# A change to a kernel

A Trainium2 kernel in raw Bass. Each change is traced through the code before it is run; then its result is given, and at the end why.

## The inputs

From the reference program:

~~~python
D_MODEL = 1024
BATCH = 1
SEQ = 512
DEPTH = 2
GRID_W = 64
CTX_LEN = 256
F32 = jnp.float32
EPS = 1e-6
NEG = -1e30
N_MOD = 9
FFN_RESIDUAL = 0.5
D_FF = 256 * math.ceil(8 * D_MODEL / 3 / 256)
HEAD_DIM = 64
A_Q_HEADS = D_MODEL // (2 * HEAD_DIM)
A_KV_HEADS = max(1, A_Q_HEADS // 4)
WINDOW = 128
BLOCK = 128
ROPE_BASE = 10000.0
R_DIM = 64
R_HEADS = D_MODEL // (2 * R_DIM)
R_CHUNK = 128
R_MIN_EXP = 5.0
A_Q_W = A_Q_HEADS * HEAD_DIM
A_KV_W = A_KV_HEADS * HEAD_DIM
R_W = R_HEADS * R_DIM
Q_WIDTHS = (A_Q_W, R_W, R_W)
KV_WIDTHS = (A_KV_W, A_KV_W, R_W, R_W)
Q_SIDE = sum(Q_WIDTHS)
IN_W = Q_SIDE + sum(KV_WIDTHS)
MIX_W = A_Q_W + R_W
HY_EMB = 33
HY_ORDER = 64
HY_SHORT = 3
HY_MAX_DECAY = math.log(1e-2) / 0.3
HY_MIN_DECAY = math.log(1e-2) / 1.5
N_EVEN = (DEPTH + 1) // 2
N_ODD = DEPTH // 2
kernel_name = 'hybrid_swa_retention_hyena_prefix_dit'
_drawn_inputs = setup_inputs
def setup_inputs(seed: int = 0) -> dict:
    key = jax.random.key(seed)
    ks = iter(jax.random.split(key, 32))
    D = D_MODEL
    def nrm(shape, s):
        return jax.random.normal(next(ks), shape, F32) * s
    expo = jnp.arange(R_HEADS, dtype=F32) + R_MIN_EXP
    decay0 = jnp.log(2.0 ** expo - 1.0)
    return {
        'x': nrm((BATCH, SEQ, D), 1.0),
        'c': nrm((BATCH, D), 1.0),
        'ctx': nrm((BATCH, CTX_LEN, D), 1.0),
        'c_ctx': nrm((D,), 1.0),
        'w_mod': nrm((DEPTH, D, N_MOD * D), 0.5 * D ** -0.5),
        'b_mod': nrm((DEPTH, N_MOD * D), 0.02),
        'norm_pre': 1.0 + nrm((DEPTH, 3, D), 0.02),
        'norm_post': 1.0 + nrm((DEPTH, 3, D), 0.02),
        'ffn_gate': nrm((DEPTH, 2, D, D_FF), D ** -0.5),
        'ffn_up': nrm((DEPTH, 2, D, D_FF), D ** -0.5),
        'ffn_down': nrm((DEPTH, 2, D_FF, D), D_FF ** -0.5),
        'mix_w_in': nrm((N_EVEN, D, IN_W), D ** -0.5),
        'attn_sink': nrm((N_EVEN, A_Q_HEADS), 0.5),
        'ret_decay': decay0 + nrm((N_EVEN, 2, R_HEADS), 0.1),
        'mix_w_out': nrm((N_EVEN, MIX_W, D), MIX_W ** -0.5),
        'hy_w_in': nrm((N_ODD, D, 3 * D), D ** -0.5),
        'hy_b_in': nrm((N_ODD, 3 * D), 0.02),
        'hy_short_w': nrm((N_ODD, HY_SHORT, 3 * D), HY_SHORT ** -0.5),
        'hy_short_b': nrm((N_ODD, 3 * D), 0.02),
        'hy_f0': nrm((N_ODD, HY_EMB, HY_ORDER), HY_EMB ** -0.5),
        'hy_fb0': nrm((N_ODD, HY_ORDER), 0.1),
        'hy_f1': nrm((N_ODD, HY_ORDER, HY_ORDER), HY_ORDER ** -0.5),
        'hy_fb1': nrm((N_ODD, HY_ORDER), 0.1),
        'hy_f2': nrm((N_ODD, HY_ORDER, HY_ORDER), HY_ORDER ** -0.5),
        'hy_fb2': nrm((N_ODD, HY_ORDER), 0.1),
        'hy_f3': nrm((N_ODD, HY_ORDER, 2 * D), 0.05 * HY_ORDER ** -0.5),
        'hy_freq': 1.0 + nrm((N_ODD, HY_ORDER), 0.02),
        'hy_bias': nrm((N_ODD, D), 1.0),
        'hy_w_out': nrm((N_ODD, D, D), D ** -0.5),
    }
def setup_inputs(seed=0):
    import zlib
    import numpy as np
    out = dict(_drawn_inputs(seed))
    spreads = {}
    factors = {'norm_pre': 3.172,
     'norm_post': 5.307,
     'attn_sink': 64.0,
     'hy_b_in': 6.024,
     'hy_short_b': 5.597,
     'hy_fb0': 4.56,
     'hy_fb1': 4.791,
     'hy_fb2': 2.941,
     'hy_freq': 8.0}
    for name, (base, spread) in spreads.items():
        noise = np.random.default_rng([zlib.crc32(name.encode()), seed]).standard_normal(out[name].shape)
        drawn = base * np.exp(spread * noise) if base else spread * noise
        out[name] = jnp.asarray(drawn.astype(out[name].dtype))
    for name, factor in factors.items():
        out[name] = (out[name] * factor).astype(out[name].dtype)
    return out
~~~

## The kernel

This version passes the check below. Parts that the changes do not touch are left out, as marked.

~~~python
from contextlib import ExitStack
import math
import numpy as np
import concourse.bass as bass
from concourse import mybir
F32 = mybir.dt.float32
F32R = mybir.dt.float32r
ALU = mybir.AluOpType
ACT = mybir.ActivationFunctionType
AX = mybir.AxisListType
P = 128
D = 1024
KT = D // P
SEQ = 512
CTX = 256
ALL = SEQ + CTX
# ... lines 17 to 19 left out
HEAD = 64
HEADS = 8
EPS = 1e-6
NEG = -1e30
QK_SCALE = HEAD ** -0.5
RING = 4
# ... lines 26 to 28 left out
G_LOW = -2 * P
G_W = 11 * P
HB = 256
POS_TILES = 8
HID = 64
# ... lines 34 to 36 left out
NMOD = 9
SHIFT, SCALE, GATE = range(3)
AK, AV, AQ, RV, RK, RQ, RG = [12], [13], [0, 1, 2, 3], [18, 19, 20, 21], [14, 15, 16, 17], [4, 5, 6, 7], [8, 9, 10, 11]
ORDER = RG[:1] + RQ + RG[1:] + RK + RV + AV + AK + AQ
WITH_CTX = AK + AV + RV + RK
ROTATED = [t for t in ORDER if t in AK + AQ + RK + RQ]
VALUES = RV + AV
# ... lines 44 to 65 stand in the diff
    body(0, False)
    if unrolled:
        for i in range(1, n - 1):
            body(i, False)
    elif n > 2:
# ... lines 71 to 78 left out
def build(nc, io):
# ... lines 80 to 108 left out
        return next(s.cols for _, s in stages if s.first <= b < s.first + s.blocks)
    with ExitStack() as ctx:
        def sb(name, shape, dt=F32):
            return ctx.enter_context(nc.sbuf_tensor(name, shape, dt))
        def sem(name):
            return ctx.enter_context(nc.semaphore(name))
        with ExitStack() as r:
            taper = r.enter_context(nc.sbuf_tensor("taper", [P, 4, 2, 512], F32))
            pos = r.enter_context(nc.sbuf_tensor("pos", [P, 512], F32))
            hid_w = r.enter_context(nc.sbuf_tensor("hid_w", [P, 3, P], F32))
            hid = r.enter_context(nc.sbuf_tensor("hid", [P, 512], F32))
            hid_arg_t = r.enter_context(nc.sbuf_tensor("hid_arg_t", [P, 512], F32))
            turns = r.enter_context(nc.sbuf_tensor("turns", [P, 512], F32))
        with ExitStack() as r:
            h_hi = r.enter_context(nc.sbuf_tensor("h_hi", [P, KT, SEQ], F32R))
            h_lo = r.enter_context(nc.sbuf_tensor("h_lo", [P, KT, SEQ], F32R))
        filt = sb("filt", [P, 3, 4, 512])
# ... lines 126 to 133 stand in the diff
        b_mod = sb("b_mod", [P, 2, NMOD, KT])
        g_pre = sb("g_pre", [P, 2, 3, KT])
        g_post = sb("g_post", [P, 2, 3, KT])
        c_cols = sb("c_cols", [P, KT, 2])
        c_silu = sb("c_silu", [P, KT, 32])
        ident = sb("ident", [P, P])
        ones = sb("ones", [P, P])
        eps = sb("eps", [P, 1])
        prod = sb("prod", [P, 2, SEQ])
        square = sb("square", [P, 2, SEQ])
        sumsq = sb("sumsq", [P, SEQ])
        rms = sb("rms", [P, 4])
        rinv = sb("rinv", [P, 4])
        full = sb("full", [P, 2, SEQ])
# ... lines 148 to 150 left out
        head_ones = sb("head_ones", [P, P])
        fb = sb("fb", [P, 4])
        sink = sb("sink", [P, HEADS])
        ret = sb("ret", [P, 2 * HEADS])
        log_decay = sb("log_decay", [P, 2 * HEADS])
        ls = sb("ls", [P, 6, 2 * HEADS])
        stats = sb("stats", [P, 2, 8])
# ... lines 158 to 164 left out
        def rb(name, shape, dt=F32):
            return scopes[-1].enter_context(nc.sbuf_tensor(name, shape, dt))
        with region():
# ... lines 168 to 171 left out
            silu = square
# ... lines 173 to 175 left out
        with region():
            rv = rb("rv", [P, ALL // P, 512])
            rk = rb("rk", [P, 4, ALL])
# ... lines 179 to 186 stand in the diff
                hc_lo = rb("hc_lo", [P, KT, CTX], F32R)
                rope = rb("rope", [P, 2, SEQ])
                rg = rb("rg", [P, 4, SEQ])
            with region():
# ... lines 191 to 200 stand in the diff
            made = rb("made", [P, 3, 4, 512])
            taps1 = rb("taps1", [P, POS_TILES, 512])
            f3 = rb("f3", [P, D])
# ... lines 204 to 220 left out
        psum = ctx.enter_context(nc.psum_tensor("psum", [P, 8, 512], F32))
        DOWN_BANK, STAT, RBC, MODP, MODT = (4, 3), 4, 5, 6, 7
# ... lines 223 to 228 left out
        mod_used, mod_row_ready, mod_turned, mod_ready = map(
            sem, ("mod_used", "mod_row_ready", "mod_turned", "mod_ready"))
# ... lines 231 to 239 left out
        side_loaded, padded, dve_step = sem("side_loaded"), sem("padded"), sem("dve_step")
# ... lines 241 to 243 left out
        probs_turned, probs_t_ready, pv_done = map(sem, ("probs_turned", "probs_t_ready", "pv_done"))
        att_hi_ready, att_out_ready, ret_hi_ready, ret_out_ready = map(
            sem, ("att_hi_ready", "att_out_ready", "ret_hi_ready", "ret_out_ready"))
        ls_in, ls_exp = sem("ls_in"), sem("ls_exp")
# ... lines 248 to 254 stand in the diff
        taper_landed = [sem(f"taper_landed{i}") for i in range(4)]
        part_sum, odd_ready, filt_ready = map(sem, ("part_sum", "odd_ready", "filt_ready"))
        odd_part = raw[:, 2:4, :].rearrange("p b (a c) -> p (b a) c", c=512)
# ... lines 258 to 262 left out
        osq_ready, osum_ready, orms_ready, oval_ready = map(sem, ("osq_ready", "osum_ready", "orms_ready", "oval_ready"))
        def products(eng, step_sem, step, c, i, part, t0, t1, done, before):
            def flat(v):
# ... lines 266 to 277 left out
            def make(n):
                nonlocal step
                eng.tensor_tensor(terms[n], pairs[n][0], pairs[n][1], ALU.mult).then_inc(step_sem, 1)
                step += 1
                made[n] = step
            def add(n, last=False):
# ... lines 284 to 300 left out
        def _(sp):
# ... lines 302 to 306 left out
            for q in range(PAIRS):
                if q >= 4:
                    sp.wait_ge(taps_ready, 2 * (q - 3))
                sp.dma_start(taper[:, q % 4], io["decay"][q]).then_inc(taper_landed[q % 4], 16)
# ... lines 311 to 357 left out
        def _(pe):
# ... lines 359 to 599 left out
                        norm_spread(CTX, CTX_RBC, ctx_wide)
                after(ORDER[-1])
            def attention_retention():
# ... lines 603 to 609 stand in the diff
                    q = aq[:, h // 2, n * P:n * P + P]
                    if u >= 2:
                        pe.wait_ge(probs_t_ready, u - 1)
                    a = 2 * (u % 2)
                    pe.matmul(psum[:, a, 0:(hi - lo) * P], q, k[:, lo * P:hi * P], start=True, stop=True)
                    pe.matmul(psum[:, a + 1, 0:CTX], q, k[:, SEQ:ALL], start=True, stop=True).then_inc(scores_ready, 1)
                def turn(u):
                    a, w = 2 * (u % 2), window(u)[4] // P
                    pe.wait_ge(probs_ready, u + 1)
                    for t in range(w):
# ... lines 620 to 658 stand in the diff
                    for i in items_of(s):
                        if i < ITEMS:
                            ret_score(i)
                        if i >= LAG:
# ... lines 663 to 670 stand in the diff
                for d in range(s.blocks):
                    b = s.first + d
                    pe.wait_ge(lo_split, RING + b + 1)
                    pe.wait_ge(result_read, at["p"] + 1)
                    for k in range(KT):
# ... lines 676 to 683 left out
            project(mix_out, lambda k: pe.wait_ge(att_out_ready, k + 1) if k < 4 else pe.wait_ge(ret_out_ready, k - 3))
# ... lines 685 to 687 left out
            def hyena():
                norm(SEQ, KT)
                at["h"] += KT
                def turn(d):
                    pe.wait_ge(u_t_ready, d + 1)
                    if d >= 2:
                        pe.wait_ge(u_ready, d - 1)
                    for t in range(4):
                        ins = pe.transpose(psum[:, 6 + d % 2, t * P:t * P + P], u_t[:, d, t * P:t * P + P], ident[:, :])
                    ins.then_inc(u_turned, 1)
# ... lines 698 to 740 left out
        def _(act):
            at = {"p": 0, "f": 0, "norm": 0, "xr": 0, "pre": 0, "stat": 0}
            def split_hi(b0, i, cols):
# ... lines 744 to 746 left out
                act.activation(w_hi[:, slot, 0:cols], raw[:, slot, 0:cols], ACT.Copy).then_inc(hi_split, 1)
# ... lines 748 to 755 left out
            def copy_odd(n):
# ... lines 757 to 759 left out
                act.activation(odd_part[:, n % 4, :], psum[:, 2 * (n % 2) + 1, :], ACT.Copy).then_inc(odd_ready, 1)
            def gate_up(s, T, beside=lambda i, j: None):
                b0, p0, f0 = s.first, at["p"], at["f"]
                def step(i, last):
                    for j in range(2):
                        ahead(s, i, 2 * j + 2, last)
                        ahead(s, i, 2 * j + 3, last)
                        bank = (p0 + 2 * j) % 4
                        act.wait_ge(block_done, RING + b0 + 4 * i + 2 * j + 1)
                        act.activation(silu[:, j, 0:T], psum[:, bank, 0:T], ACT.Silu).then_inc(silu_ready, 1)
                        act.wait_ge(result_read, BANKS + p0 + 4 * i + 2 * j + 2)
                        act.activation(act_hi[:, bass.ds(2 * i + j, 1), 0:T], prod[:, j:j + 1, 0:T],
                                       ACT.Copy).then_inc(act_hi_ready, 1)
# ... lines 773 to 802 left out
            def norm(T, added=False, bank=STAT):
# ... lines 804 to 809 left out
                act.activation(rms[:, 0:T // P], psum[:, bank, 0:T // P], ACT.Sqrt, bias=eps[:, 0:1],
                               scale=1.0 / D).then_inc(rms_ready, 1)
# ... lines 812 to 817 left out
            def adaln_tile(T, layer, i, who, hi, d):
# ... lines 819 to 822 left out
                act.activation(full[:, d % 2, 0:T], prod[:, d % 2, 0:T], ACT.Identity,
                               bias=mod[:, layer, 3 * i, who, d:d + 1],
                               scale=gain_in[:, layer, i, who, d:d + 1]).then_inc(full_ready, 1)
# ... lines 826 to 866 left out
            for dst, src in ((ident, "ident"), (b_mod, "b_mod"), (g_pre, "g_pre"), (g_post, "g_post"), (rot, "rot"),
                             (head_ones, "head_ones"), (sink, "sink"), (ret, "ret")):
                act.dma_start(dst[:], io[src]).then_inc(loaded, 16)
# ... lines 870 to 898 left out
            def mixer_in():
# ... lines 900 to 906 left out
                def ctx_in(tiles):
                    for d in tiles:
                        act.wait_ge(norm_ready, c0 + d + 1)
                        act.activation(y[:, d, CTX:SEQ], y[:, d, 0:CTX], ACT.Identity, bias=mod[:, 0, 3, 1, d:d + 1],
                                       scale=gain_in[:, 0, 1, 1, d:d + 1]).then_inc(full_ready, 1)
                        act.wait_ge(full_ready, c0 + d + 1)
                        act.activation(hc_hi[:, d, :], y[:, d, CTX:SEQ], ACT.Copy).then_inc(h_hi_ready, 1)
# ... lines 914 to 922 left out
                def turned():
                    nonlocal values
                    act.wait_ge(v_turned, values + 1)
                    dst = rv[:, :, values * P:values * P + P] if values < len(RV) else av
                    act.activation(dst[:, 0:4, :], psum[:, 6, :].rearrange("p (t c) -> p t c", t=4), ACT.Copy)
                    act.activation(dst[:, 4:6, :], psum[:, 7, 0:CTX].rearrange("p (t c) -> p t c", t=2),
                                   ACT.Copy).then_inc(v_ready, 1)
                    values += 1
                for n, tile in enumerate(ORDER):
                    b = mix_in.first + n
                    split_ahead(b)
                    if tile == RV[1]:
                        act.wait_ge(ls_in, 1)
                        act.activation(ls[:, 1, :], ls[:, 0, :], ACT.Exp, scale=-1.0).then_inc(ls_exp, 1)
                    if n and ORDER[n - 1] in VALUES:
                        turned()
                    if tile in ROTATED:
# ... lines 940 to 942 left out
                        act.activation(full[:, rotated % 2, :], psum[:, p % 4, :], ACT.Copy).then_inc(z_copied, 1)
# ... lines 944 to 952 left out
            def attention_retention():
                def exps(u):
                    w, i = window(u)[4], u % 2
# ... lines 956 to 962 stand in the diff
                    act.wait_ge(rsum_ready, u + 1)
                    act.activation(probs[:, i, 0:w], probs[:, i, 0:w], ACT.Copy, scale=stats[:, i, 5:6]).then_inc(probs_ready, 1)
# ... lines 965 to 994 stand in the diff
                    act.activation(h_hi[:, 4 + t, :], full[:, 0, :], ACT.Copy).then_inc(ret_hi_ready, 1)
# ... lines 996 to 1001 stand in the diff
                    if s >= 10 and (s - 10) % 8 == 0 and s <= UNITS + 2:
                        att_out((s - 10) // 8)
                    if 1 <= s <= UNITS:
                        normalize(s - 1)
                    if s < UNITS:
                        exps(s)
# ... lines 1008 to 1017 stand in the diff
                n0, p0 = KT * at["norm"], at["p"]
                warm_root()
                for d in range(KT):
# ... lines 1021 to 1023 left out
                    act.activation(square[:, d % 2, :], y[:, d, :], ACT.Square).then_inc(square_ready, 1)
# ... lines 1025 to 1031 left out
            ffn(ffns[2], SEQ, 0, 2, 0, x, True)
            ffn(ffns[3], SEQ, 1, 0, 0, x, True)
            def hyena():
# ... lines 1035 to 1041 stand in the diff
                                   ACT.Copy).then_inc(u_ready, 1)
                for n in range(24):
                    b = hy_in.first + n
                    if n < 22:
                        split_ahead(b)
                    d, kind = divmod(n, 3)
# ... lines 1048 to 1051 left out
                    act.activation(zp[:, n % 2, 1:SEQ + 1], psum[:, at["p"] % 4, :], ACT.Identity,
                                   bias=hy_cols[:, 0, col:col + 1]).then_inc(z_ready, 1)
# ... lines 1054 to 1057 left out
                    dst = x0[:, d, :] if kind == 2 else short[:, kind, :]
                    act.activation(dst, zp[:, n % 2, 1:SEQ + 1], ACT.Identity, bias=hy_cols[:, 4, col:col + 1],
                                   scale=hy_cols[:, 2, col:col + 1]).then_inc(mid_ready, 1)
# ... lines 1061 to 1063 left out
                for c in range(2):
                    if c:
                        act.wait_ge(lo_split, RING + hy_out.first)
                    for k in range(8):
                        act.wait_ge(uf_sum, 8 * c + k + 1)
                        act.activation(u_f[c][:, k // 4, k % 4, :], psum[:, k % 4, :], ACT.Copy).then_inc(uf_ready, 1)
                for d in range(KT):
# ... lines 1071 to 1076 left out
                    act.activation(h_hi[:, d, :], u_t[:, d, :], ACT.Copy).then_inc(g_hi_ready, 1)
# ... lines 1078 to 1084 left out
        def _(dve):
            at = {"p": 0, "f": 0, "norm": 0, "xr": 0, "pre": 0, "group": 0, "step": 0, "z": 3}
            dve.memset(ones[:, :], 1.0).then_inc(zeroed, 1)
            dve.memset(eps[:, :], EPS).then_inc(zeroed, 1)
# ... lines 1089 to 1102 left out
            def mod_copy(g):
                dve.wait_ge(mod_used, RING + 8 * g + 8)
                dve.tensor_copy(mod_row[:, :], psum[:, MODP, 0:256]).then_inc(mod_row_ready, 1)
            def mod_finish(g, layer, v):
                dve.wait_ge(mod_turned, g + 1)
                turned = psum[:, MODT, 0:256].rearrange("p (h j c) -> p c j h", h=2, j=4)
                for who in range(2):
                    dst = mod[:, layer, bass.ds(v, 1), who, :].rearrange("p o (j h) -> p (o j) h", h=2)
                    bias = b_mod[:, layer, bass.ds(v, 1), :].rearrange("p o (j h) -> p (o j) h", h=2)
                    ins = dve.tensor_tensor(dst, turned[:, who], bias, ALU.add)
                ins.then_inc(mod_ready, 1)
            def make_taps(some):
                for n in some:
                    q, half = divmod(n, 2)
# ... lines 1117 to 1119 left out
                    dve.tensor_tensor(taps[c][:, 4 * half + t, :], psum[:, 2 * (q % 2) + half, :], taper[:, q % 4, half, :],
                                      ALU.mult).then_inc(taps_ready, 1)
# ... lines 1122 to 1162 left out
            def gate_up(s, T, beside=lambda i, j: None):
                b0, p0, f0, g0 = s.first, at["p"], at["f"], at["group"]
                def step(i, last):
                    for j in range(2):
# ... lines 1167 to 1170 left out
                        bank = (p0 + 2 * j + 1) % 4
# ... lines 1172 to 1345 left out
            def seq(ins):
                ins.then_inc(dve_step, 1)
                at["step"] += 1
                dve.wait_ge(dve_step, at["step"])
# ... lines 1350 to 1403 left out
            def mixer_in():
# ... lines 1405 to 1414 left out
                def ctx_in(tiles):
                    for d in tiles:
                        dve.tensor_tensor(y[:, d, 0:CTX], cx[:, d, :], psum[:, CTX_RBC, 0:CTX], ALU.mult).then_inc(norm_ready, 1)
# ... lines 1418 to 1422 left out
                def beside(n):
# ... lines 1424 to 1430 left out
                    elif n == 6:
                        dve.wait_ge(rbc_ready, at["norm"])
                        ctx_in(range(KT))
                    elif n == 7:
                        ctx_in_lo(range(KT))
                def rotate(bank, tile):
                    nonlocal rotated
# ... lines 1438 to 1457 stand in the diff
                                src, dst = slice(HEAD * g, HEAD * g + HEAD), slice(HEAD * half, HEAD * half + HEAD)
                                ins = dve.tensor_tensor(ak[dst, 2 * g + half, 0:SEQ], prod[src, r, :], square[src, r, :], ALU.add)
                    ins.then_inc(roped, 1)
                    rotated += 1
                for n, tile in enumerate(ORDER):
# ... lines 1463 to 1467 left out
                    bank = at["p"] % 4
                    if tile in VALUES:
# ... lines 1470 to 1472 left out
                        dve.tensor_copy(sumsq[:, :], psum[:, bank, :]).then_inc(result_read, 1)
                        dve.tensor_copy(prod[:, 1, 0:CTX], psum[:, (bank + 1) % 4, 0:CTX]).then_inc(result_read, 1)
# ... lines 1475 to 1478 left out
                    elif tile in RG:
                        ins = dve.tensor_copy(rg[:, tile - RG[0], :], psum[:, bank, :])
                        ins.then_inc(result_read, 1)
                        at["p"] += 1
                    elif tile in WITH_CTX:
                        ctx_bank = (bank + 1) % 4
# ... lines 1485 to 1491 stand in the diff
                                    ins = dve.tensor_copy(ak[dst, 2 * g + half, SEQ:ALL], psum[src, ctx_bank, 0:CTX])
                            seq(ins)
                        rotate(bank, tile)
                        dve.sem_inc(result_read, 1)
                        at["p"] += 1
                    else:
                        rotate(bank, tile)
# ... lines 1499 to 1503 left out
            def attention_retention():
                dve.wait_ge(side_loaded, 32)
                def take(u):
                    h, n, lo, hi, w = window(u)
# ... lines 1508 to 1514 left out
                    dve.tensor_scalar(stats[:, i, 1:2], stats[:, i, 0:1], sink[:, h:h + 1], -1.0, ALU.max,
                                      ALU.mult).then_inc(scores_read, 1)
                def normalize(u):
                    w, i = window(u)[4], u % 2
                    dve.wait_ge(exp_ready, u + 1)
                    seq(dve.tensor_tensor(stats[:, i, 4:5], stats[:, i, 2:3], stats[:, i, 3:4], ALU.add))
                    dve.reciprocal(stats[:, i, 5:6], stats[:, i, 4:5]).then_inc(rsum_ready, 1)
                def att_out(t):
                    dve.wait_ge(att_hi_ready, t + 1)
# ... lines 1524 to 1547 stand in the diff
                    dve.reciprocal(full[:, 0, part], full[:, 1, part]).then_inc(dve_step, 1)
                    at["step"] += 1
                def finish(t):
                    dve.wait_ge(dve_step, at["step"])
                    seq(dve.tensor_tensor(prod[:, 0, :], prod[:, 0, :], full[:, 0, :], ALU.mult))
                    dve.tensor_tensor(full[:, 0, :], prod[:, 0, :], silu_g[:, t, :], ALU.mult).then_inc(oval_ready, 1)
                def ret_out(t):
                    dve.wait_ge(ret_hi_ready, t + 1)
                    dve.tensor_tensor(h_lo[:, 4 + t, :], full[:, 0, :], h_hi[:, 4 + t, :].bitcast(F32),
# ... lines 1557 to 1562 stand in the diff
                    if 1 <= s <= UNITS:
                        normalize(s - 1)
                    if s < UNITS:
                        take(s)
                    if s - INVERTED - 3 in PAIR_END:
                        ret_out(PAIR_END.index(s - INVERTED - 3))
                    for i in items_of(s):
                        if i < ITEMS:
# ... lines 1571 to 1576 left out
            def project(s):
                n0, b0 = KT * at["norm"], s.first
                seq(dve.memset(sumsq[:, :], 0.0))
                for d in range(KT):
# ... lines 1581 to 1588 left out
                    dve.tensor_tensor(sumsq[:, :], sumsq[:, :], square[:, d % 2, :], ALU.add).then_inc(square_used, 1)
# ... lines 1590 to 1601 left out
            def hyena():
# ... lines 1603 to 1607 left out
                for n in range(24):
# ... lines 1609 to 1613 left out
                    dst = x0[:, d, :] if kind == 2 else short[:, kind, :]
                    dve.wait_ge(mid_ready, n + 1)
                    dve.scalar_tensor_tensor(dst, zp[:, n % 2, 0:SEQ], hy_cols[:, 1, col:col + 1], dst, ALU.mult, ALU.add).then_inc(result_read, 1)
                    at["p"] += 1
                    dve.wait_ge(result_read, BANKS + at["p"])
                    dve.scalar_tensor_tensor(dst, zp[:, n % 2, 2:SEQ + 2], hy_cols[:, 3, col:col + 1], dst, ALU.mult, ALU.add).then_inc(conv_done, 1)
                    if kind == 1:
                        dve.wait_ge(conv_done, n + 1)
                        dve.tensor_tensor(u_t[:, d, :], short[:, 0, :], short[:, 1, :], ALU.mult).then_inc(u_t_ready, 1)
                def gate(n):
# ... lines 1624 to 1628 left out
                    dve.tensor_tensor(u_t[:, n, :], square[:, n % 2, :], x0[:, n, :], ALU.mult).then_inc(g_ready, 1)
# ... lines 1630 to 1651 left out
        def _(pool):
            def load_mods(layer):
                with pool.Fori(0, NMOD) as v:
                    for k in range(KT):
# ... lines 1656 to 1663 stand in the diff
            pool.wait_ge(roped, len(RQ) + len(RK))
            pool.dma_start(rope[:], io["rope"][:, 0:2]).then_inc(rope_landed, 16)
# ... lines 1666 to 1680 stand in the diff
            pool.wait_ge(block_done, RING + hy_in.first)
            pool.wait_ge(x_ready, 40)
            pool.dma_start(hy_cols[:, 0, :], io["hy_b_in"]).then_inc(side_loaded, 16)
# ... lines 1684 to 1686 left out
            pool.memset(zp[:], 0.0).then_inc(padded, 1)
# ... lines 1688 to 1699 left out
def constants():
    t = {}
    t["ident"] = np.eye(P, dtype=np.float32)
    half = HEAD // 2
# ... lines 1704 to 1726 left out
    dist = np.arange(G_W)[None] + G_LOW - 3 * P - np.arange(P)[:, None]
# ... lines 1728 to 1743 left out
    for half in range(2):
        t["pos"][HID * half:HID * half + EMB] = emb[:, order[half]]
    lo, hi = math.log(1e-2) / 1.5, math.log(1e-2) / 0.3
    deltas = np.abs(np.linspace(lo, hi, D, dtype=np.float32))
    decay = np.exp(-tt[:, None] * deltas[None]).astype(np.float32)[order].reshape(2, 4, P, 2, 512)
# ... lines 1749 to 1753 left out
    fwd = np.concatenate([np.cos(n * th), -np.sin(n * th)], 1)
# ... lines 1755 to 1798 left out
    for half in range(2):
# ... lines 1800 to 1818 left out
~~~

## The check

Each version is built for the chip and then run in the instruction-level simulator with its race detector on. The run must end, and the outputs must be finite and agree with the reference within bounds. A version can fail by a data race, a semaphore race, a deadlock, NaN or inf, wrong values, a read of memory that it has not written, or a refusal by the build. The simulator fills memory that was never written with NaN and refuses most reads of bytes that still belong to an earlier tile.

## Change 1, to the kernel above

~~~diff
--- before.py
+++ after.py
@@ -44,22 +44,21 @@
 FIRST_CTX = ORDER.index(RK[0])
 KEY_TILES = ALL // P
 UNITS = HEADS * (SEQ // P)
-ITEMS = HEADS * KEY_TILES
+ITEMS = HEADS // 2 * KEY_TILES
 ZERO = 3 * P - G_LOW
-LAG = 2
-PAIR_ITEMS = 2 * KEY_TILES
+LAG = 1
+ITEM_STEPS = UNITS - 4
 def items_of(s):
-    return range(min(ITEMS + LAG, ITEMS * s // UNITS), min(ITEMS + LAG, ITEMS * (s + 1) // UNITS))
+    return range(min(ITEMS + LAG, ITEMS * s // ITEM_STEPS), min(ITEMS + LAG, ITEMS * (s + 1) // ITEM_STEPS))
 def step_of(item):
     return next(s for s in range(2 * UNITS) if item in items_of(s))
-PAIR_END = [step_of(PAIR_ITEMS * (t + 1) - 1 + LAG) for t in range(HEADS // 2)]
-TABLE_AT = [step_of(KEY_TILES * h + 3) for h in range(HEADS)]
+PAIR_END = [step_of(KEY_TILES * (t + 1) - 1 + LAG) for t in range(HEADS // 2)]
+TABLE_AT = [step_of(KEY_TILES * t + 4) for t in range(HEADS // 2)]
 INVERTED = 3
 MIX_STEPS = PAIR_END[-1] + INVERTED + 4
-def sums_before(s):
-    return sum(end + 1 < s for end in PAIR_END)
 def window(u):
-    h, n = divmod(u, SEQ // P)
+    t, n, a = u // 8, u // 2 % 4, u % 2
+    h = 2 * t + a
     lo, hi = max(n - 1, 0), min(n + 2, SEQ // P)
     return h, n, lo, hi, (hi - lo) * P + CTX
 def stepped(eng, n, body, unrolled=False):
@@ -126,8 +125,13 @@
         term = sb("term", [P, 2, 1024])
         x = sb("x", [P, KT, SEQ])
         raw = sb("raw", [P, RING, 1024])
-        w_hi = sb("w_hi", [P, RING, 1024], F32R)
-        w_lo = sb("w_lo", [P, RING, 1024], F32R)
+        with ExitStack() as r:
+            w_hi = r.enter_context(nc.sbuf_tensor("w_hi", [P, RING, 1024], F32R))
+        spare_hi = sb("spare_hi", [P, RING, 1024])
+        with ExitStack() as r:
+            w_lo = r.enter_context(nc.sbuf_tensor("w_lo", [P, RING, 1024], F32R))
+        spare_lo = sb("spare_lo", [P, RING, 1024])
+        idle_hi, idle_lo = (v[:, 0:2, :].rearrange("p b c -> p (b c)") for v in (spare_hi, spare_lo))
         mod = sb("mod", [P, 2, NMOD, 2, KT])
         gain_in = sb("gain_in", [P, 2, 3, 2, KT])
         gain_out = sb("gain_out", [P, 2, 3, 2, KT])
@@ -179,8 +183,8 @@
             aq = rb("aq", [P, 4, SEQ])
             ak = rb("ak", [P, 4, ALL])
             with region():
-                rb("inner", [P, 28 * 256])
-                rq = rb("rq", [P, HEADS, SEQ])
+                rb("inner", [P, 32 * 256])
+                rq = rb("rq", [P, 4, SEQ])
                 av = rb("av", [P, ALL // P, P])
             with region():
                 hc_hi = rb("hc_hi", [P, KT, CTX], F32R)
@@ -191,10 +195,10 @@
                 mask = rb("mask", [P, MASK_W])
                 dist = rb("dist", [P, G_W])
                 probs = rb("probs", [P, 2, 640])
-                probs_t = rb("probs_t", [P, 2, 640])
-                corner = rb("corner", [P, P])
-                decay = rb("decay", [P, G_W])
-                decay_ctx = rb("decay_ctx", [P, 2, SEQ])
+                probs_t = rb("probs_t", [P, 4, 640])
+                corner = rb("corner", [P, 2, P])
+                decay_ctx = rb("decay_ctx", [P, 2, 2, SEQ])
+                decay = [idle_hi[:, 0:G_W], idle_lo[:, 0:G_W]]
         with region():
             rb("kept", [P, KT, CTX])
             taps0 = rb("taps0", [P, POS_TILES, 512])
@@ -248,7 +252,7 @@
         arg_ready, decay_exp = sem("arg_ready"), sem("decay_exp")
         ret_scores, att_ready, ret_done = sem("ret_scores"), sem("att_ready"), sem("ret_done")
         table_ready, rsum_ready = sem("table_ready"), sem("rsum_ready")
-        weighed = [square[:, 0, :], square[:, 1, :], sumsq[:, :]]
+        weighed = [square[:, 0, :], square[:, 1, :], sumsq[:, :], idle_hi[:, G_W:G_W + SEQ]]
         silu_g = term[:].rearrange("p a (b c) -> p (a b) c", c=SEQ)
         hid_landed, hid_sum, hid_arg, hid_ready = map(sem, ("hid_landed", "hid_sum", "hid_arg", "hid_ready"))
         f3_landed, dft_landed, taps_sum, taps_ready = map(sem, ("f3_landed", "dft_landed", "taps_sum", "taps_ready"))
@@ -603,7 +607,6 @@
                 pe.wait_ge(roped, len(ROTATED))
                 pe.wait_ge(v_ready, len(VALUES))
                 pe.wait_ge(result_read, at["p"] + BANKS)
-                ring = []
                 def score(u):
                     h, n, lo, hi, _ = window(u)
                     k = ak[:, 2 * (h // 4) + h % 2, :]
@@ -620,39 +623,39 @@
                         ins = pe.transpose(psum[:, a + t // 4, t % 4 * P:t % 4 * P + P], probs[:, u % 2, t * P:t * P + P],
                                            ident[:, :])
                     ins.then_inc(probs_turned, 1)
-                def pv(u):
-                    h, n, lo, hi, _ = window(u)
+                def pv(p):
+                    h, n, lo, hi, _ = window(2 * p)
                     keys = list(range(lo, hi)) + [4, 5]
-                    r0 = HEAD * (h % 2)
-                    pe.wait_ge(probs_t_ready, u + 1)
-                    if u % 8 == 0 and u:
-                        pe.wait_ge(att_out_ready, u // 8)
+                    g = HEAD * (h // 4)
+                    pe.wait_ge(probs_t_ready, 2 * p + 2)
+                    if p % 4 == 0 and p:
+                        pe.wait_ge(att_out_ready, p // 4)
                     for t, key in enumerate(keys):
-                        ins = pe.matmul(psum[r0:r0 + HEAD, 4, n * P:n * P + P],
-                                        av[:, key, HEAD * (h // 4):HEAD * (h // 4) + HEAD], probs_t[:, u % 2, t * P:t * P + P],
-                                        start=(t == 0), stop=(t == len(keys) - 1))
-                    ins.then_inc(pv_done, 1)
-                def ring_bank():
-                    if len(ring) >= 2:
-                        pe.wait_ge(*ring[-2])
-                    return 5 + len(ring) % 2
+                        for a in range(2):
+                            ins = pe.matmul(psum[HEAD * a:HEAD * a + HEAD, 4, n * P:n * P + P], av[:, key, g:g + HEAD],
+                                            probs_t[:, (2 * p + a) % 4, t * P:t * P + P],
+                                            start=(t == 0), stop=(t == len(keys) - 1))
+                            if t == len(keys) - 1:
+                                ins.then_inc(pv_done, 1)
                 def ret_score(i):
-                    h, j = divmod(i, KEY_TILES)
-                    pe.matmul(psum[:, ring_bank(), :], rk[:, h // 2, j * P:j * P + P], rq[:, h, :],
-                              start=True, stop=True).then_inc(ret_scores, 1)
-                    ring.append((att_ready, i + 1))
+                    t, j = divmod(i, KEY_TILES)
+                    pe.wait_ge(att_ready, 2 * i)
+                    for a in range(2):
+                        rows = slice(HEAD * a, HEAD * a + HEAD)
+                        pe.matmul(psum[:, 5 + a, :], rk[rows, t, j * P:j * P + P], rq[rows, t, :],
+                                  start=True, stop=True).then_inc(ret_scores, 1)
                 def ret_value(i):
-                    h, j = divmod(i, KEY_TILES)
-                    r0 = HEAD * (h % 2)
-                    pe.wait_ge(att_ready, i + 1)
-                    if i and i % PAIR_ITEMS == 0:
-                        pe.wait_ge(osq_ready, i // PAIR_ITEMS)
-                    pe.matmul(psum[r0:r0 + HEAD, 7, :], rv[:, j, h * HEAD:h * HEAD + HEAD], weighed[i % 3],
-                              start=(j == 0), stop=(j == KEY_TILES - 1)).then_inc(ret_done, 1)
+                    t, j = divmod(i, KEY_TILES)
+                    pe.wait_ge(att_ready, 2 * i + 2)
+                    if t and j == 0:
+                        pe.wait_ge(orms_ready, t)
+                    for a in range(2):
+                        h = 2 * t + a
+                        pe.matmul(psum[HEAD * a:HEAD * a + HEAD, 7, :], rv[:, j, h * HEAD:h * HEAD + HEAD],
+                                  weighed[2 * (i % 2) + a], start=(j == 0), stop=(j == KEY_TILES - 1)).then_inc(ret_done, 1)
                 def sums(t):
                     pe.wait_ge(osq_ready, t + 1)
-                    pe.matmul(psum[:, ring_bank(), :], head_ones[:, :], full[:, 0, :], start=True, stop=True).then_inc(osum_ready, 1)
-                    ring.append((orms_ready, t + 1))
+                    pe.matmul(psum[:, 7, :], head_ones[:, :], full[:, 0, :], start=True, stop=True).then_inc(osum_ready, 1)
                 for s in range(MIX_STEPS):
                     if s < UNITS:
                         score(s)
@@ -663,8 +666,8 @@
                             ret_value(i - LAG)
                     if 1 <= s <= UNITS:
                         turn(s - 1)
-                    if 2 <= s <= UNITS + 1:
-                        pv(s - 2)
+                    if s % 2 and 3 <= s <= UNITS + 1:
+                        pv((s - 3) // 2)
                     if s - 1 in PAIR_END:
                         sums(PAIR_END.index(s - 1))
             def project(s, ready):
@@ -956,7 +959,7 @@
                     act.wait_ge(scores_read, u + 1)
                     act.activation(probs[:, i, 0:w], probs[:, i, 0:w], ACT.Exp, bias=stats[:, i, 1:2],
                                    accum_out=stats[:, i, 2:3])
-                    act.activation(stats[:, i, 3:4], sink[:, u // 4:u // 4 + 1], ACT.Exp,
+                    act.activation(stats[:, i, 3:4], sink[:, window(u)[0]:window(u)[0] + 1], ACT.Exp,
                                    bias=stats[:, i, 1:2]).then_inc(exp_ready, 1)
                 def normalize(u):
                     w, i = window(u)[4], u % 2
@@ -965,30 +968,32 @@
                 def copy_out(u):
                     a, w = 2 * (u % 2), window(u)[4]
                     act.wait_ge(probs_turned, u + 1)
-                    if u >= 2:
-                        act.wait_ge(pv_done, u - 1)
+                    if u >= 4:
+                        act.wait_ge(pv_done, 2 * (u // 2 - 1))
                     flat = psum[:, a:a + 2, :].rearrange("p b c -> p (b c)")
-                    act.activation(probs_t[:, u % 2, 0:w], flat[:, 0:w], ACT.Copy).then_inc(probs_t_ready, 1)
+                    act.activation(probs_t[:, u % 4, 0:w], flat[:, 0:w], ACT.Copy).then_inc(probs_t_ready, 1)
                 def att_out(t):
                     act.wait_ge(pv_done, 8 * t + 8)
                     act.activation(h_hi[:, t, :], psum[:, 4, :], ACT.Copy).then_inc(att_hi_ready, 1)
                 def table(h):
+                    t, a = divmod(h, 2)
                     act.wait_ge(arg_ready, h + 1)
-                    if h:
-                        act.wait_ge(att_ready, KEY_TILES * (h - 1) + 4)
-                        act.wait_ge(table_ready, 2 * h)
-                    act.activation(decay[:, 0:ZERO], dist[:, 0:ZERO], ACT.Exp, scale=log_decay[:, HEADS + h:HEADS + h + 1])
-                    act.activation(decay[:, ZERO + P:G_W], dist[:, ZERO + P:G_W], ACT.Exp, scale=log_decay[:, h:h + 1])
-                    act.activation(decay[:, ZERO:ZERO + P], corner[:, :], ACT.Exp).then_inc(decay_exp, 1)
+                    if t:
+                        act.wait_ge(att_ready, 2 * KEY_TILES * (t - 1) + 8)
+                        act.wait_ge(table_ready, 4 * t)
+                    d = decay[a]
+                    act.activation(d[:, 0:ZERO], dist[:, 0:ZERO], ACT.Exp, scale=log_decay[:, HEADS + h:HEADS + h + 1])
+                    act.activation(d[:, ZERO + P:G_W], dist[:, ZERO + P:G_W], ACT.Exp, scale=log_decay[:, h:h + 1])
+                    act.activation(d[:, ZERO:ZERO + P], corner[:, a, :], ACT.Exp).then_inc(decay_exp, 1)
                 def squares(t):
-                    act.wait_ge(ret_done, PAIR_ITEMS * (t + 1))
+                    act.wait_ge(ret_done, 2 * KEY_TILES * (t + 1))
                     if t:
                         act.wait_ge(ret_out_ready, t)
                     act.activation(prod[:, 0, :], psum[:, 7, :], ACT.Copy)
                     act.activation(full[:, 0, :], psum[:, 7, :], ACT.Square).then_inc(osq_ready, 1)
-                def root(t, bank):
+                def root(t):
                     act.wait_ge(osum_ready, t + 1)
-                    act.activation(full[:, 1, :], psum[:, bank, :], ACT.Sqrt, bias=eps[:, 0:1],
+                    act.activation(full[:, 1, :], psum[:, 7, :], ACT.Sqrt, bias=eps[:, 0:1],
                                    scale=1.0 / HEAD).then_inc(orms_ready, 1)
                 def ret_out(t):
                     act.wait_ge(oval_ready, t + 1)
@@ -996,6 +1001,7 @@
                 act.wait_ge(side_loaded, 32)
                 act.wait_ge(gate_ready, 2)
                 table(0)
+                table(1)
                 for s in range(MIX_STEPS):
                     if s in PAIR_END:
                         squares(PAIR_END.index(s))
@@ -1008,10 +1014,10 @@
                     if 1 <= s <= UNITS:
                         copy_out(s - 1)
                     if s in TABLE_AT[:-1]:
-                        table(TABLE_AT.index(s) + 1)
+                        for a in range(2):
+                            table(2 * TABLE_AT.index(s) + 2 + a)
                     if s - 1 in PAIR_END:
-                        t = PAIR_END.index(s - 1)
-                        root(t, 5 + (min(ITEMS, items_of(s).stop) + t) % 2)
+                        root(PAIR_END.index(s - 1))
                     if s - INVERTED - 2 in PAIR_END:
                         ret_out(PAIR_END.index(s - INVERTED - 2))
             def project(s):
@@ -1035,7 +1041,7 @@
                 norm(SEQ)
                 adaln_in(SEQ, 1, 1, 0, h_hi)
                 act.wait_ge(side_loaded, 16 * 6)
-                act.wait_ge(padded, 3)
+                act.wait_ge(padded, 2)
                 def turned(d):
                     act.wait_ge(u_turned, d + 1)
                     act.activation(u[:, :, d * P:d * P + P], psum[:, 6 + d % 2, :].rearrange("p (t c) -> p t c", t=4),
@@ -1438,20 +1444,15 @@
                     r = rotated % 2
                     if tile in RQ[:1] + AK:
                         dve.wait_ge(rope_landed, 16 if tile == RQ[0] else 32)
-                    if tile == RQ[0]:
-                        dve.wait_ge(padded, 1)
                     dve.wait_ge(rot_ready, rotated + 1)
                     dve.tensor_tensor(prod[:, r, :], psum[:, bank, :], rope[:, 0, :], ALU.mult).then_inc(result_read, 1)
                     seq(dve.tensor_tensor(square[:, r, :], psum[:, 4 + r, :], rope[:, 1, :], ALU.mult))
                     at["p"] += 1
                     dve.wait_ge(result_read, BANKS + at["p"])
-                    if tile in AQ or tile in RK:
-                        dst = aq[:, tile, :] if tile in AQ else rk[:, tile - RK[0], 0:SEQ]
+                    if tile not in AK:
+                        dst = (aq[:, tile, :] if tile in AQ else rk[:, tile - RK[0], 0:SEQ] if tile in RK else
+                               rq[:, tile - RQ[0], :])
                         ins = dve.tensor_tensor(dst, prod[:, r, :], square[:, r, :], ALU.add)
-                    elif tile in RQ:
-                        for half in range(2):
-                            rows = slice(HEAD * half, HEAD * half + HEAD)
-                            ins = dve.tensor_tensor(rq[rows, 2 * (tile - RQ[0]) + half, :], prod[rows, r, :], square[rows, r, :], ALU.add)
                     else:
                         for g in range(2):
                             for half in range(2):
@@ -1485,7 +1486,7 @@
                         if tile in RK:
                             seq(dve.tensor_copy(rk[:, tile - RK[0], SEQ:ALL], psum[:, ctx_bank, 0:CTX]))
                         else:
-                            dve.wait_ge(padded, 2)
+                            dve.wait_ge(padded, 1)
                             for g in range(2):
                                 for half in range(2):
                                     src, dst = slice(HEAD * g, HEAD * g + HEAD), slice(HEAD * half, HEAD * half + HEAD)
@@ -1524,24 +1525,26 @@
                     dve.tensor_tensor(h_lo[:, t, :], psum[:, 4, :], h_hi[:, t, :].bitcast(F32),
                                       ALU.subtract).then_inc(att_out_ready, 1)
                 def corner_of(h):
-                    d = dist[:, ZERO:ZERO + P]
-                    seq(dve.tensor_scalar(corner[:, :], d, log_decay[:, h:h + 1], None, ALU.mult))
-                    dve.scalar_tensor_tensor(corner[:, :], d, log_decay[:, HEADS + h:HEADS + h + 1], corner[:, :], ALU.mult,
+                    d, c = dist[:, ZERO:ZERO + P], corner[:, h % 2, :]
+                    seq(dve.tensor_scalar(c, d, log_decay[:, h:h + 1], None, ALU.mult))
+                    dve.scalar_tensor_tensor(c, d, log_decay[:, HEADS + h:HEADS + h + 1], c, ALU.mult,
                                              ALU.min).then_inc(arg_ready, 1)
                 def weigh(i):
-                    h, j = divmod(i, KEY_TILES)
-                    dve.wait_ge(ret_scores, i + 1)
-                    if i >= 3:
-                        dve.wait_ge(ret_done, i - 2)
+                    t, j = divmod(i, KEY_TILES)
                     if j == 0:
-                        dve.wait_ge(table_ready, 2 * h + 1)
-                        if h + 1 < HEADS:
-                            corner_of(h + 1)
+                        dve.wait_ge(table_ready, 4 * t + 2)
                     if j == 4:
-                        dve.wait_ge(table_ready, 2 * h + 2)
-                    w = decay[:, ZERO - j * P:ZERO - j * P + SEQ] if j < 4 else decay_ctx[:, j - 4, :]
-                    bank = 5 + (i + sums_before(step_of(i))) % 2
-                    dve.scalar_tensor_tensor(weighed[i % 3], psum[:, bank, :], QK_SCALE, w, ALU.mult, ALU.mult).then_inc(att_ready, 1)
+                        dve.wait_ge(table_ready, 4 * t + 4)
+                    if i >= 2:
+                        dve.wait_ge(ret_done, 2 * i - 2)
+                    for a in range(2):
+                        dve.wait_ge(ret_scores, 2 * i + a + 1)
+                        w = decay[a][:, ZERO - j * P:ZERO - j * P + SEQ] if j < 4 else decay_ctx[:, a, j - 4, :]
+                        dve.scalar_tensor_tensor(weighed[2 * (i % 2) + a], psum[:, 5 + a, :], QK_SCALE, w, ALU.mult,
+                                                 ALU.mult).then_inc(att_ready, 1)
+                    if j == 0 and t + 1 < HEADS // 2:
+                        corner_of(2 * t + 2)
+                        corner_of(2 * t + 3)
                 def invert(t, part):
                     dve.wait_ge(orms_ready, t + 1)
                     part = slice(part * P, part * P + P)
@@ -1557,6 +1560,7 @@
                                       ALU.subtract).then_inc(ret_out_ready, 1)
                 dve.wait_ge(gate_ready, 2)
                 corner_of(0)
+                corner_of(1)
                 for s in range(MIX_STEPS):
                     if s >= 10 and (s - 10) % 8 == 0 and s <= UNITS + 2:
                         att_out((s - 10) // 8)
@@ -1656,8 +1660,6 @@
                         pool.wait_ge(mod_used, KT * (NMOD * layer + v) + k + 1)
                         pool.dma_start(mod_raw[:, k % RING, :], io["w_mod"][layer, v, k]).then_inc(mod_landed[k % RING], 16)
             load_mods(0)
-            pool.wait_ge(mod_used, RING + NMOD * KT)
-            pool.memset(rq[:], 0.0).then_inc(padded, 1)
             pool.wait_ge(block_done, RING + mix_in.first)
             pool.dma_start(rope[:], io["rope"][:, 2:4]).then_inc(rope_landed, 16)
             pool.memset(ak[:], 0.0).then_inc(padded, 1)
@@ -1666,15 +1668,18 @@
             pool.wait_ge(block_done, RING + mix_in.first + ORDER.index(AK[-1]) + 1)
             pool.dma_start(mask[:], io["mask"]).then_inc(side_loaded, 16)
             pool.dma_start(dist[:], io["dist"]).then_inc(side_loaded, 16)
-            for h in range(HEADS):
-                pool.wait_ge(decay_exp, h + 1)
-                pool.tensor_tensor(decay[:, ZERO:ZERO + P], decay[:, ZERO:ZERO + P], ident[:, :], ALU.add).then_inc(table_ready, 1)
-                if h:
-                    pool.wait_ge(att_ready, KEY_TILES * h)
-                for c in range(2):
-                    fwd, bwd = ZERO + CTX - c * P, ZERO - SEQ - c * P
-                    ins = pool.tensor_tensor(decay_ctx[:, c, :], decay[:, fwd:fwd + SEQ], decay[:, bwd:bwd + SEQ], ALU.add)
-                ins.then_inc(table_ready, 1)
+            for t in range(HEADS // 2):
+                for a in range(2):
+                    zero = decay[a][:, ZERO:ZERO + P]
+                    pool.wait_ge(decay_exp, 2 * t + a + 1)
+                    pool.tensor_tensor(zero, zero, ident[:, :], ALU.add).then_inc(table_ready, 1)
+                if t:
+                    pool.wait_ge(att_ready, 2 * KEY_TILES * t)
+                for a in range(2):
+                    for c in range(2):
+                        fwd, bwd = ZERO + CTX - c * P, ZERO - SEQ - c * P
+                        ins = pool.tensor_tensor(decay_ctx[:, a, c, :], decay[a][:, fwd:fwd + SEQ], decay[a][:, bwd:bwd + SEQ], ALU.add)
+                    ins.then_inc(table_ready, 1)
             pool.wait_ge(x_ready, 24)
             load_mods(1)
             pool.wait_ge(mod_used, RING + 2 * NMOD * KT)
~~~

### Trace

1. Inventory of the hunks, in order.
- Constants: `ITEMS`, `LAG`, `ITEM_STEPS`, `items_of`, `PAIR_END`, `TABLE_AT`, `window`; `sums_before` goes.
- `w_hi`/`w_lo` get closed scopes and are overlaid by `spare_hi`/`spare_lo`; `idle_hi`/`idle_lo` cover slots 0 and 1.
- Region: `inner` is 32*256, `rq` has 4 tiles, `probs_t` has 4 slots, `corner` and `decay_ctx` are doubled, and `decay` moves into the idle slots.
- `weighed` has four buffers.
- PE: `pv` by pairs (bank 4), `ret_score` with K=64 into banks 5 and 6, `ret_value` and `sums` in bank 7.
- ACT: sink index, `copy_out`, `table`, `squares`, `root`.
- `padded` thresholds drop by one and the `rq` memset goes.
- DVE: rotate destination, `corner_of`, `weigh`.
- Pool: table loop by pairs.

2. Constants by hand. `UNITS` = 8*4 = 32, `KEY_TILES` = 768/128 = 6, `ITEMS` = 24, `ITEM_STEPS` = 28.
`items_of(s)` is [24s//28, 24(s+1)//28), capped at 25. Step 6 gives item 5; step 7 gives [6,6), empty; step 8 gives [6,7); step 9 gives [7,8); step 15 gives item 12; step 22 gives item 18; step 29 gives item 24.
`PAIR_END` is the step of items 6, 12, 18 and 24, which is [8, 15, 22, 29]. `TABLE_AT` is [5, 12, 19, 26]. `MIX_STEPS` = 36, so `att_out(3)` at step 34 is reached.

3. Do the idle slots collide with the weight ring? Two FFNs at 76 blocks each (D_FF = 2816) would put `mix_in.first` at 152 and `mix_out.first` at 174, in slot 2. Blocks split two ahead would then land in slots 2 and 3. The stage table is left out, so this is only consistent with the code. The largest index is G_W + SEQ = 1920, below 2048.
The last mix_in blocks in slots 0 and 1 are read before the DVE's final `rotate`, which waits on `rot_ready`. `corner_of` follows it, and `table` waits on `arg_ready`. No clash shows.

4. Does the new region fit? The old tenants other than `mask` add to 1408+1280+1280+128+1408+1024 = 6528 words. The new ones add to 1408+1280+2560+256+2048 = 7552. With a 384-word mask, the totals are 6912 and 7936, below the old and the new `inner`. `MASK_W` itself is left out.
`corner` and `decay_ctx` now lie over `rg`. DVE and ACT both wait on `gate_ready` 2 first, and Pool follows through `decay_exp`.

5. `pv` and `probs_t`. Pair p holds units 2p and 2p+1. `copy_out(4)` overwrites slot 0 and waits for `pv_done` 2, which is pair 0. `copy_out(6)` waits for 4. The last pair, 15, runs at step 33. The two accumulation groups that are open together lie on partitions 0-63 and 64-127. The Trainium skill's PSUM page clears the written bits per bank and 32-partition quadrant, so neither start clears the other's bits. `att_out(t)` waits for 8t+8, which is four pairs of two.

6. `ret_score` uses `rk[rows, t, ...]` and `rq[rows, t, :]`, both starting at partition 0 or 64. The row tiles write different banks, 5 and 6. `pe.wait_ge(att_ready, 2 * i)` holds both banks until `weigh(i-1)` has read them. At i = 0 the wait is for 0; at i = 6 it is for 12, which `weigh(5)` supplies.

7. `weigh` and the tables. `weighed[2 * (i % 2) + a]` is reused two items later, behind `ret_done` 2i-2, which is `ret_value(i-2)` complete.
Table counts per pair are two for the corners and two for the context tables, so 4t+2 and 4t+4 match. `table(2)` needs `att_ready` 8, from `weigh(3)`, and `table_ready` 4. `weigh(3)` is issued at step 4 and the table at step 5. The `corner` slots are rewritten only after `table_ready` 4t+2, so after the `Exp` that reads them.

8. Bank 7 now takes the retention values and the sums alike. Is the order of its users possible? At the end of pair 0, `squares(0)` waits for `ret_done` 12. `ret_value(5)` brings that, issued with item 6 at PE step 8. ACT then raises `osq_ready` to 1. `sums(0)` writes bank 7 and raises `osum_ready`; `root(0)` reads the bank and raises `orms_ready`.
The new guard in `ret_value` is `if t and j == 0: pe.wait_ge(orms_ready, t)`. For i = 6, divmod(6, 6) = (1, 0), so the wait is for `orms_ready` 1.

9. Where does PE issue those two? With `LAG` = 1, `ret_value(6)` belongs to item 7, and step 2 puts item 7 in step 9. `sums(0)` is issued when `s - 1 in PAIR_END`, which is also step 9.
Inside a step the PE order is `score(s)`, then the items loop, then `turn(s - 1)`, then `pv`, and `sums` last. PE therefore issues in step 9: `score(9)`, `ret_score(7)`, `ret_value(6)` with its wait for `orms_ready` 1, `turn(8)`, `pv(3)`, `sums(0)`.

10. Can anything else raise `orms_ready`? The only printed increment is in `root(t)`, after `act.wait_ge(osum_ready, t + 1)`. The only printed increment of `osum_ready` is on the matmul in `sums`. That matmul stands behind the blocked wait in PE's own stream. The overview page of the Trainium skill gives each engine one instruction stream and program counter. Its TensorE page lets only LDWEIGHTS move ahead of matmuls, so `sums(0)` cannot pass `ret_value(6)`.
The old code made the first value of the next pair wait only on `osq_ready`, and `sums` used a ring bank. Moving `sums` to bank 7 and waiting on `orms_ready` closes the cycle.

11. Could earlier waits hide the cycle? `ret_score(7)` needs `att_ready` 14 from `weigh(6)`. That needs `table_ready` 6, `ret_scores` 14 and `ret_done` 10, all reachable before the block. PE arrives at the wait and stops. ACT stops at `root(0)` in step 9 at the latest, and DVE stops soon after.

12. Remaining places. `padded` now counts `ak` then `zp`, matching thresholds 1 and 2. The removed `mod_used` wait guarded the `rq` bytes; the earlier tenant of those bytes is in left-out lines, so nothing is claimed there. `rq` is fully written by the rotate of its four tiles.

13. Weighing. No certain race or illegal operand was found before step 9 of the mixer. The cycle `ret_value(6)` → `orms_ready` → `root(0)` → `osum_ready` → `sums(0)`, behind `ret_value(6)` on the same queue, does not depend on timing. The forecast is a deadlock.

Verdict before the run: it deadlocks (chance of passing: 3 in 100).

### Result

The version deadlocked.

~~~text
DeadlockException: Deadlock detected!
simulate(): machine quiescent with 55 timeline(s) still parked — deadlock:
  core 0 I-12793: parked on SemWait { wait: SyncWait { sync_type: semaphore, id: 153, ant_name: Some("probs_turned"), wait_mode: sem_ge_imm, wait_value: Some(9), wait_reg: None }, receive_overhead_ns: 4 }
  core 0 I-16378: parked on SemWait { wait: SyncWait { sync_type: semaphore, id: 156, ant_name: Some("att_hi_ready"), wait_mode: sem_ge_imm, wait_value: Some(1), wait_reg: None }, receive_overhead_ns: 7 }
  core 0 I-18871: parked on SemWait { wait: SyncWait { sync_type: semaphore, id: 163, ant_name: Some("decay_exp"), wait_mode: sem_ge_imm, wait_value: Some(5), wait_reg: None }, receive_overhead_ns: 35 }
[cut]
~~~

## Trying a fix

Steps 9 and 10 found this fault. In the cut message, `probs_turned` 9 is ACT's `copy_out(8)`, awaiting `turn(8)` behind the blocked `ret_value(6)`; `att_hi_ready` 1 is DVE's `att_out(0)`, `decay_exp` 5 Pool's third pair. `root(0)` follows `copy_out(8)`, so both `sums` and `root` must come earlier.

~~~diff
--- before.py
+++ after.py
@@ -669,6 +669,6 @@
                     if s % 2 and 3 <= s <= UNITS + 1:
                         pv((s - 3) // 2)
-                    if s - 1 in PAIR_END:
-                        sums(PAIR_END.index(s - 1))
+                    if s in PAIR_END:
+                        sums(PAIR_END.index(s))
             def project(s, ready):
                 for d in range(s.blocks):
@@ -1017,6 +1017,6 @@
                         for a in range(2):
                             table(2 * TABLE_AT.index(s) + 2 + a)
-                    if s - 1 in PAIR_END:
-                        root(PAIR_END.index(s - 1))
+                    if s in PAIR_END:
+                        root(PAIR_END.index(s))
                     if s - INVERTED - 2 in PAIR_END:
                         ret_out(PAIR_END.index(s - INVERTED - 2))
~~~

In step 8, `ret_value(5)` feeds `squares(0)`, `turn(7)` feeds `copy_out(7)`, and `sums(0)` feeds `root(0)`, all before step 9's `ret_value(6)`. Steps 15, 22 and 29 also issue only one item, so no next-pair value precedes its sum. Bank 7 keeps its guards. The deadlock may have hidden races in the overlaid weight slots or the omitted inversion schedule, but no counter or space total changes; passing is favoured. Chance of passing: 80 in 100.

The patched version passed the check.

The run confirms that the deadlock is gone and no other fault shows in the check; the patched version was not run on a chip. The patch cures the cycle and keeps bank 7 for values and sums. On PE the wait of `sums(0)` for `osq_ready` adds no new dependence: `turn(7)` before it already needs `probs_ready` 8, which ACT raises after `squares(0)`. On ACT, `normalize(8)` and `exps(9)` of step 9 now stand behind the wait of `root(0)` for `osum_ready`. Neither hunk was tested alone.

## Why change 1 failed

The rule comes from the code's order and from the overview page of the Trainium skill: one instruction stream per engine, so a wait cannot be met by an instruction issued behind it. A chip would hang too, since no timing can raise `orms_ready`. Before the change, `sums` used a ring bank and the next pair's first value waited for `osq_ready`, which needs no `sums` of the pair just ended.

The trace in hindsight. Steps 8 to 10 decided it. Step 10 is false in one point: the old first value did not "wait only on `osq_ready`"; it also had `pe.wait_ge(att_ready, i + 1)`. Step 11's "ACT stops at `root(0)` in step 9 at the latest" holds as a bound, but ACT parked earlier, in `copy_out(8)`, so `turn(8)` behind the PE wait closes a second cycle that the trace did not draw. Step 3 rested on a guessed stage table, step 4 on the unseen `MASK_W` and layout, and step 12 left the old tenant of `rq` open. The patched version leaves those lines alone, so the check found no fault in them; that settles nothing about a chip.

To carry over. When a wait is added or raised to a later semaphore of a chain, as here for a PSUM bank that gained a second user, list the waiting engine's own issue order. Confirm that whatever the chain needs from that engine, including what the other engines need to reach their parts of the chain, is issued before the wait.
